# A change to a kernel

A Trainium2 kernel in raw Bass for eight cores. Each change is traced through the code before it is run; then its result is given, and at the end why.

## The inputs

From the reference program:

~~~python
D_MODEL = 1024
BATCH = 16
SEQ = 2048
DEPTH = 1
D_MIX = D_MODEL
D_CONV = D_MIX // 2
CONV_WIDTH = 31
D_POOL = D_MIX - D_CONV
POOL_WINDOWS = (2, 4, 8, 16)
POOL_GROUPS = len(POOL_WINDOWS)
POOL_GROUP_DIM = D_POOL // POOL_GROUPS
D_IN = 2 * D_CONV + D_POOL
N_MEM = 256
XATTN_HEADS = 4
XATTN_HEAD_DIM = D_MODEL // XATTN_HEADS
D_FF = 2816
FFN_CONV_WIDTH = 3
EPS = 1e-6
def setup_inputs(seed: int = 0) -> dict:
    key = jax.random.key(seed)
    ks = jax.random.split(key, 24)
    f32 = jnp.float32
    def nrm(k, shape, scale):
        return jax.random.normal(k, shape, f32) * scale
    def gain(k, shape):
        return 1.0 + 0.05 * jax.random.normal(k, shape, f32)
    L = DEPTH
    return {
        "x": jax.random.normal(ks[0], (BATCH, SEQ, D_MODEL), f32),
        "mem": jax.random.normal(ks[1], (BATCH, N_MEM, D_MODEL), f32),
        "norm_mix_g": gain(ks[2], (L, D_MODEL)),
        "w_in": nrm(ks[3], (L, D_MODEL, D_IN), D_MODEL ** -0.5),
        "conv_dw_w": nrm(ks[4], (L, CONV_WIDTH, D_CONV), CONV_WIDTH ** -0.5),
        "conv_dw_b": nrm(ks[5], (L, D_CONV), 0.02),
        "conv_ln_g": gain(ks[6], (L, D_CONV)),
        "conv_ln_b": nrm(ks[7], (L, D_CONV), 0.02),
        "pool_w": nrm(ks[8], (L, POOL_GROUPS, POOL_GROUP_DIM, POOL_GROUP_DIM), POOL_GROUP_DIM ** -0.5),
        "pool_scale": gain(ks[9], (L, D_POOL)),
        "w_out": nrm(ks[10], (L, D_MIX, D_MODEL), D_MIX ** -0.5),
        "norm_xattn_g": gain(ks[11], (L, D_MODEL)),
        "norm_mem_g": gain(ks[12], (L, D_MODEL)),
        "w_q": nrm(ks[13], (L, D_MODEL, D_MODEL), D_MODEL ** -0.5),
        "w_kv": nrm(ks[14], (L, D_MODEL, 2 * D_MODEL), D_MODEL ** -0.5),
        "w_o": nrm(ks[15], (L, D_MODEL, D_MODEL), D_MODEL ** -0.5),
        "norm_ffn_g": gain(ks[16], (L, D_MODEL)),
        "w_up": nrm(ks[17], (L, D_MODEL, 2 * D_FF), D_MODEL ** -0.5),
        "ffn_dw_w": nrm(ks[18], (L, FFN_CONV_WIDTH, 2 * D_FF), FFN_CONV_WIDTH ** -0.5),
        "ffn_dw_b": nrm(ks[19], (L, 2 * D_FF), 0.02),
        "w_down": nrm(ks[20], (L, D_FF, D_MODEL), D_FF ** -0.5),
        "norm_final_g": gain(ks[21], (D_MODEL,)),
    }
~~~

## The kernel

This version passes the check below. Parts that the changes do not touch are left out, as marked.

~~~python
import numpy as np
from contextlib import ExitStack
import concourse.bass as bass
import concourse.mybir as mybir
from concourse.bass_utils import run_bass_kernel_spmd
F32 = mybir.dt.float32
BF16 = mybir.dt.bfloat16
I32 = mybir.dt.int32
AF = mybir.ActivationFunctionType
ALU = mybir.AluOpType
AX = mybir.AxisListType
NCORES = 8
NSEQ = 2
D = 1024
KD = 8
SEQ = 2048
BT = 512
NB = NSEQ * SEQ // BT
BPS = SEQ // BT
NTILE = NB * 4
NMEM = 256
DFF = 2816
NFF = DFF // 128
CW = 31
NJ = 9
EPS = 1e-6
WRING = 6
DOWN_AT = (1, 4, 7, 10, 13, 16, 19, 21)
T3_AT = (8, 11, 14, 17)
V_GMIX, V_GX, V_GMEM, V_GFFN = 0, 8, 16, 24
V_CB, V_LNG, V_LNB, V_PSC = 32, 48, 64, 80
V_FW = 84
V_FB = V_FW + 44 * 3
V_CW = V_FB + 44
V_N = V_CW + 16 * NJ * 4
class Sig:
    def __init__(self, sem, table, first):
        self.sem = sem
        self.n = 0
        self.table = table
        self.first = first
    def ev(self, key, by=1):
        self.n += by
        self.table[key] = self.n
        return self.sem, by
    def at(self, key):
        return self.sem, (self.table.get(key, 1) if self.first else self.table[key])
def build_program():
    tables = {}
    emit_program(tables, True)
    return emit_program(tables, False)
def emit_program(tables, first):
    nc = bass.Bass("TRN2", target_bir_lowering=False)
    dx = nc.dram_tensor("x", [NSEQ, SEQ, D], F32, kind="ExternalInput").ap()
    dmem = nc.dram_tensor("mem", [NSEQ, NMEM, D], F32, kind="ExternalInput").ap()
    dvec = nc.dram_tensor("vecs", [128, V_N], F32, kind="ExternalInput").ap()
    dgfin = nc.dram_tensor("gfinb", [128, D], F32, kind="ExternalInput").ap()
    dw_in = nc.dram_tensor("w_in", [128, 12, KD, 128], F32, kind="ExternalInput").ap()
    dpoolw = nc.dram_tensor("pool_w", [128, 4, 128], F32, kind="ExternalInput").ap()
    dw_out = nc.dram_tensor("w_out", [128, KD, D], F32, kind="ExternalInput").ap()
    dw_qt = nc.dram_tensor("w_qt", [128, KD, D], F32, kind="ExternalInput").ap()
    dw_k = nc.dram_tensor("w_k", [128, KD, D], F32, kind="ExternalInput").ap()
    dw_v = nc.dram_tensor("w_v", [128, KD, D], F32, kind="ExternalInput").ap()
    dw_o = nc.dram_tensor("w_o", [128, KD, D], F32, kind="ExternalInput").ap()
    dw_up = nc.dram_tensor("w_up", [NFF * 128, 2 * D], F32, kind="ExternalInput").ap()
    dw_down = nc.dram_tensor("w_down", [128, NFF, D], F32, kind="ExternalInput").ap()
    dx1 = nc.dram_tensor("x1", [NSEQ, SEQ, D], F32, kind="Internal").ap()
    dx2 = nc.dram_tensor("x2", [NSEQ, SEQ, D], F32, kind="Internal").ap()
    dwub = nc.dram_tensor("wub", [NFF * 128, 2 * D], BF16, kind="Internal").ap()
    dout = nc.dram_tensor("out", [NSEQ, SEQ, D], F32, kind="ExternalOutput").ap()
    with ExitStack() as st:
# ... lines 72 to 74 left out
        def alloc(shape, dt, at):
            sz = 2 if dt == BF16 else 4
            for s_ in shape[1:]:
                sz *= s_
            off = at[0]
            at[0] += (sz + 31) // 32 * 32
            assert at[0] <= top, ("SBUF overflow", at[0] - top)
            nalloc[0] += 1
            return nc.alloc_sbuf_tensor_at("t%d" % nalloc[0], list(shape), dt, offset=off)
# ... lines 84 to 86 left out
        vecs = alloc([128, V_N], F32, cur)
        gx16 = alloc([128, KD], F32, cur)
        invc = alloc([128, 4, 4, 4], F32, cur)
        fH = alloc([128, 2, 44, 2], F32, cur)
# ... lines 91 to 106 left out
        w_in = alloc([128, 12, KD, 128], BF16, o)
        hT = alloc([128, 2, KD, BT], BF16, o)
        th = alloc([128, 2, BT], F32, o)
        glT = alloc([128, 4, BT], BF16, o)
        xin = alloc([128, 4, D], F32, o)
        upT = alloc([128, 4, 4, 132], F32, o)
        tmp = alloc([128, 2, 4, 132], F32, o)
        identf = tmp[:, 0, :, :].rearrange("p a b -> p (a b)")[:, 0:128]
        mask = tmp[:, 1, 0, 0:32]
        lst = alloc([128, 4, 128], F32, o)
        assert o[0] <= C0
        o = [C0]
        convw = alloc([128, 16, NJ * 4, 32], BF16, o)
        Z = alloc([128, 2, 16, 136], BF16, o)
# ... lines 121 to 133 left out
        KT = alloc([128, KD, BT], BF16, o)
        A = alloc([128, 2, KD, D], BF16, o)
# ... lines 136 to 139 left out
        VT = alloc([128, KD, BT], BF16, o)
        o = [F0]
        VW = alloc([128, 2, KD, D], BF16, o)
# ... lines 143 to 148 left out
        o = [C0]
        wdn = alloc([128, NFF, D], BF16, o)
        assert o[0] <= F0
        o = [F0]
        act1 = alloc([128, NFF, BT], BF16, o)
        Ub = alloc([128, 2, 2, 514], F32, o)
        assert o[0] <= G0
        o = [G0]
        wup = alloc([128, WRING, KD, 2, 128], BF16, o)
        P = alloc([128, 2, 4, NMEM], BF16, o)
        PT = alloc([128, 2, KD, 128], BF16, o)
        gfinb = alloc([128, D], F32, [G0 + 24576])
        actT = [act0, act1]
        ptb = [st.enter_context(nc.psum_tensor("ptb%d" % i, [128, 1024], BF16)) for i in range(2)]
        pmb = [st.enter_context(nc.psum_tensor("pmb%d" % i, [128, 512], F32)) for i in range(6)]
        def sig(name):
            return Sig(st.enter_context(nc.semaphore("s_" + name)), tables.setdefault(name, {}), first)
        cst, cwd, cwv, dgx = sig("cst"), sig("cwd"), sig("cwv"), sig("dgx")
        d_vec, d_pw, d_gf = sig("d_vec"), sig("d_pw"), sig("d_gf")
        d_win = [sig("d_win%d" % i) for i in range(6)]
        d_wout, d_wk, d_wqt, d_wv, d_wo, d_wdn = sig("d_wout"), sig("d_wk"), sig("d_wqt"), sig("d_wv"), sig("d_wo"), sig("d_wdn")
        d_wub = sig("d_wub")
        d_xin = [sig("d_xin%d" % i) for i in range(4)]
        d_xr = [sig("d_xr%d" % i) for i in range(4)]
        d_st = [sig("d_st%d" % i) for i in range(4)]
        d_xb = [sig("d_xb%d" % i) for i in range(8)]
        d_sb = [sig("d_sb%d" % i) for i in range(8)]
        d_wup = [sig("d_wup%d" % i) for i in range(WRING)]
        d_Z, d_y = [sig("d_Z0"), sig("d_Z1")], sig("d_y")
        nr, sq, rv, hn, tr, te = sig("nr"), sig("sq"), sig("rv"), sig("hn"), sig("tr"), sig("te")
        m_gate, th_, m_val, glu, m_pool, ucp = sig("m_gate"), sig("th"), sig("m_val"), sig("glu"), sig("m_pool"), sig("ucp")
        ptree, pled, zhal, uhal = sig("ptree"), sig("pled"), sig("zhal"), sig("uhal")
        m_conv, hc_, hsq_, lred, m_stat, lsm = sig("m_conv"), sig("hc"), sig("hsq"), sig("lred"), sig("m_stat"), sig("lsm")
        lap, lap2, yln, m_pp, psc, m_wout, xw = sig("lap"), sig("lap2"), sig("yln"), sig("m_pp"), sig("psc"), sig("m_wout"), sig("xw")
        m_k, kte, m_a, ate, m_vt, vte, m_vw, vwe = [sig(n) for n in ("m_k", "kte", "m_a", "ate", "m_vt", "vte", "m_vw", "vwe")]
        kted, ated, vted, vwed = [sig(n) for n in ("kted", "ated", "vted", "vwed")]
        m_s, smax, sneg, pex, srec, psl, m_pt, pte, m_o, xo = [sig(n) for n in ("m_s", "smax", "sneg", "pex", "srec", "psl", "m_pt", "pte", "m_o", "xo")]
        m_up, fhs, fu, fa, fc1, fc2, fsi, fgt, m_dn, xd, fin = [sig(n) for n in ("m_up", "fhs", "fu", "fa", "fc1", "fc2", "fsi", "fgt", "m_dn", "xd", "fin")]
        PB = {}
        TB = {}
        def vcol(c0, n=1):
            return vecs[:, c0:c0 + n]
        def rcol(ph, t):
            return ("mix", "att", "ffn", "fin").index(ph) * 32 + t if ph != "mem" else 128 + t
        def mix_rows(d, b, i):
            r0 = (b % BPS) * BT
            return d[b // BPS, r0:r0 + BT, :].rearrange("(m p) n -> p m n", p=4)[i]
        def rows(d, t):
            r0 = (t % (SEQ // 128)) * 128
            return d[t // (SEQ // 128), r0:r0 + 128, :]
        def tensor(e):
# ... lines 200 to 202 left out
            def bank(key, sg, done):
                i = ring[0] % 6
                ring[0] += 1
                if i in hold:
                    e.wait_ge(*hold[i][0].at(hold[i][1]))
                hold[i] = (sg, done)
                PB[key] = pmb[i]
                return pmb[i]
            def tbank(key, sg):
                i = ring[1] % 2
                ring[1] += 1
                if i in thold:
                    e.wait_ge(*thold[i][0].at(thold[i][1]))
                thold[i] = (sg, key)
                TB[key] = ptb[i]
                return ptb[i]
            def mms(out, pairs):
                n = len(pairs)
                for i, (l, r) in enumerate(pairs):
                    ins = e.matmul(out, lhsT=l, rhs=r, start=(i == 0), stop=(i == n - 1))
                return ins
            def transposes(ph, t):
                key = (ph, t)
                e.wait_ge(*hn.at(key))
                tb = tbank(key, te)
                for k in range(KD):
                    ins = e.transpose(out=tb[:, k * 128:(k + 1) * 128], in_=hb[:, t % 2, k * 128:(k + 1) * 128], identity=ident[:])
                ins.then_inc(*tr.ev(key))
            def stage1(b):
                e.wait_ge(*te.at(("mix", b * 4 + 3)))
                h = hT[:, b % 2]
                for c in range(4):
                    if b == 0:
                        e.wait_ge(*d_win[c].at(0))
                    bk = bank(("gate", b, c), th_, (b, c))
                    mms(bk[:], [(w_in[:, 2 * c, k, :], h[:, k, :]) for k in range(KD)]).then_inc(*m_gate.ev((b, c)))
                    bk = bank(("val", b, c), glu, (b, c))
                    mms(bk[:], [(w_in[:, 2 * c + 1, k, :], h[:, k, :]) for k in range(KD)]).then_inc(*m_val.ev((b, c)))
                    if b + 1 < NB:
                        transposes("mix", (b + 1) * 4 + c)
                for g in range(4):
                    if b == 0 and g % 2 == 0:
                        e.wait_ge(*d_win[4 + g // 2].at(0))
                    bk = bank(("pool", b, g), ucp, (b, g))
                    mms(bk[:], [(w_in[:, 8 + g, k, :], h[:, k, :]) for k in range(KD)]).then_inc(*m_pool.ev((b, g)))
            def poolproj(b):
                if b == 0:
                    e.wait_ge(*d_pw.at(0))
                for g in range(4):
                    e.wait_ge(*pled.at((b, g)))
                    bk = bank(("pp", b, g), psc, (b, g))
                    mms(bk[:], [(poolw[:, g, :], plT[b % 2][:, g, :])]).then_inc(*m_pp.ev((b, g)))
            def conv(b):
                if b == 0:
                    e.wait_ge(*cwd.at("all"))
                    e.wait_ge(*cwv.at("all"))
                e.wait_ge(*d_Z[b % 2].at(b))
                e.wait_ge(*zhal.at(b))
                for q in range(4):
                    bk = bank(("conv", b, q), hc_, (b, q))
                    for k in range(4):
                        ct = q * 4 + k
                        for j in range(NJ):
                            ins = e.matmul(bk[:, k * 128:(k + 1) * 128], lhsT=convw[:, ct, j * 4:(j + 1) * 4, :].rearrange("p q c -> p (q c)"),
                                           rhs=Z[:, b % 2, ct, 8 - j:136 - j], start=(j == 0), stop=(j == NJ - 1))
                    ins.then_inc(*m_conv.ev((b, q)))
            def stat(b):
                e.wait_ge(*lred.at((b, 1)))
                bk = bank(("stat", b), lsm, (b, 2))
                e.matmul(bk[:, 0:256], lhsT=blk[:], rhs=lsum[:].rearrange("p a m -> p (a m)"), start=True, stop=True).then_inc(*m_stat.ev(b))
            def wout(b, g):
                if g == 0:
                    if b == 0:
                        e.wait_ge(*d_wout.at(0))
                    e.wait_ge(*psc.at((b, 3)))
                    e.wait_ge(*d_y.at(b))
                i, hf = g // 2, g % 2
                bk = bank(("wout", b, g), xw, (b, g))
                mms(bk[:], [(yT[:, k, i * 128:(i + 1) * 128], w_out[:, k, hf * 512:(hf + 1) * 512]) for k in range(KD)]).then_inc(*m_wout.ev((b, g)))
            def keys():
                e.wait_ge(*te.at(("mem", 3)))
                e.wait_ge(*d_wk.at(0))
                for c in range(KD):
                    bk = bank(("k", c), kted if c % 2 else kte, c)
                    mms(bk[:], [(wk[:, k, c * 128:(c + 1) * 128], memT[:, k, :]) for k in range(KD)]).then_inc(*m_k.ev(c))
            def fold_q():
                e.wait_ge(*d_wqt.at(0))
                for h in range(4):
                    e.wait_ge(*kte.at(2 * h))
                    e.wait_ge(*kted.at(2 * h + 1))
                    for k in range(KD):
                        bk = bank(("a", h, k), ated if k % 2 else ate, (h, k))
                        mms(bk[:], [(wqt[:, 2 * h + cc, k * 128:(k + 1) * 128], KT[:, 2 * h + cc, :]) for cc in range(2)]).then_inc(*m_a.ev((h, k)))
            def values():
                e.wait_ge(*d_wv.at(0))
                for c in range(KD):
                    bk = bank(("vt", c), vted if c % 2 else vte, c)
                    mms(bk[:], [(wv[:, k, c * 128:(c + 1) * 128], memT[:, k, :]) for k in range(KD)]).then_inc(*m_vt.ev(c))
            def fold_o():
                e.wait_ge(*d_wo.at(0))
                e.wait_ge(*vte.at(6))
                e.wait_ge(*vted.at(7))
                for s in range(2):
                    for kk in range(KD):
                        h, kc = kk // 2, kk % 2
                        for hf in range(2):
                            bk = bank(("vw", s, kk, hf), vwed if hf else vwe, (s, kk))
                            mms(bk[:], [(VT[:, 2 * h + cc, s * 256 + kc * 128:s * 256 + (kc + 1) * 128], wo[:, 2 * h + cc, hf * 512:(hf + 1) * 512])
                                        for cc in range(2)]).then_inc(*m_vw.ev((s, kk, hf)))
            def scores(t):
                b, i = t // 4, t % 4
                s = b // BPS
                if t == 0:
                    e.wait_ge(*ate.at((3, 6)))
                    e.wait_ge(*ated.at((3, 7)))
                e.wait_ge(*te.at(("att", t)))
                for hf in range(2):
                    bk = bank(("s", t, hf), pex, (t, 2 * hf + 1))
                    mms(bk[:], [(hT2[:, b % 2, k, i * 128:(i + 1) * 128], A[:, s, k, hf * 512:(hf + 1) * 512]) for k in range(KD)]).then_inc(*m_s.ev((t, hf)))
            def probs_t(t):
                e.wait_ge(*psl.at(t))
                tb = tbank(("pt", t), pte)
                for kk in range(KD):
                    h, kc = kk // 2, kk % 2
                    ins = e.transpose(out=tb[:, kk * 128:(kk + 1) * 128], in_=P[:, t % 2, h, kc * 128:(kc + 1) * 128], identity=ident[:])
                ins.then_inc(*m_pt.ev(t))
            def att_out(t):
                s = t // (NTILE // 2)
                if t == 0:
                    e.wait_ge(*vwe.at((1, 7)))
                    e.wait_ge(*vwed.at((1, 7)))
                e.wait_ge(*pte.at(("pt", t)))
                for hf in range(2):
                    bk = bank(("o", t, hf), xo, (t, hf))
                    mms(bk[:], [(PT[:, t % 2, kk, :], VW[:, s, kk, hf * 512:(hf + 1) * 512]) for kk in range(KD)]).then_inc(*m_o.ev((t, hf)))
            def up(b, j):
                n = b * NFF + j
                e.wait_ge(*d_wup[n % WRING].at(n))
                for xi in range(2):
                    bk = bank(("up", b, j, xi), fa, (b, j, xi))
                    mms(bk[:], [(wup[:, n % WRING, k, xi, :], hT2[:, b % 2, k, :]) for k in range(KD)]).then_inc(*m_up.ev((b, j, xi)))
            def down(b, g):
                if g == 0:
                    if b == 0:
                        e.wait_ge(*d_wdn.at(0))
                    e.wait_ge(*fgt.at((b, NFF - 1)))
                i, hf = g // 2, g % 2
                bk = bank(("dn", b, g), xd, (b, g))
                mms(bk[:], [(actT[b % 2][:, j, i * 128:(i + 1) * 128], wdn[:, j, hf * 512:(hf + 1) * 512]) for j in range(NFF)]).then_inc(*m_dn.ev((b, g)))
            e.wait_ge(*cst.at("all"))
            for i in range(4):
                transposes("mix", i)
# ... lines 355 to 398 left out
        def scalar(e):
            hblast = {}
            jklast = []
            def square(ph, t, src):
                c = rcol(ph, t)
                if jklast:
                    e.wait_ge(*sq.at(jklast.pop()))
                e.activation(out=jk[:], in_=src, func=AF.Square, scale=1.0 / 32.0, accum_out=ssb[:, c:c + 1]).then_inc(*sq.ev((ph, t)))
                jklast.append((ph, t))
            def normed(ph, t, src):
                c = rcol(ph, t)
                e.wait_ge(*rv.at((ph, t)))
                if t % 2 in hblast:
                    e.wait_ge(*tr.at(hblast[t % 2]))
                e.activation(out=hb[:, t % 2, :], in_=src, func=AF.Copy, scale=rstd[:, c:c + 1]).then_inc(*hn.ev((ph, t)))
                hblast[t % 2] = (ph, t)
            def tanh(b, c):
                if c >= 2 or b:
                    e.wait_ge(*glu.at((b, c - 2) if c >= 2 else (b - 1, c + 2)))
                e.wait_ge(*m_gate.at((b, c)))
                e.activation(out=th[:, c % 2, :], in_=PB["gate", b, c][:], func=AF.Tanh, scale=0.5).then_inc(*th_.ev((b, c)))
            def upool(b, g):
                e.wait_ge(*m_pool.at((b, g)))
                if b:
                    e.wait_ge(*pled.at((b - 1, g)))
                    e.wait_ge(*uhal.at(b))
                e.copy(out=upT[:, g, :, 4:132], in_=PB["pool", b, g][:].rearrange("p (a m) -> p a m", a=4)).then_inc(*ucp.ev((b, g)))
            def conv_sq(b, h):
                e.wait_ge(*hc_.at((b, 2 * h + 1)))
                if b:
                    e.wait_ge(*lred.at((b - 1, 1)))
                e.activation(out=hsq[:, 8 * h:8 * h + 8, :], in_=hc[:, 8 * h:8 * h + 8, :], func=AF.Square).then_inc(*hsq_.ev((b, h)))
            def pscale(b):
                if b:
                    e.wait_ge(*m_wout.at((b - 1, 7)))
                for g in range(4):
                    e.wait_ge(*m_pp.at((b, g)))
                    e.activation(out=yT[:, 4 + g, :], in_=PB["pp", b, g][:], func=AF.Copy, scale=vcol(V_PSC + g)).then_inc(*psc.ev((b, g)))
            def silu(b):
                if b:
                    e.wait_ge(*d_y.at(b - 1))
                for ct in range(16):
                    if ct % 8 == 0:
                        e.wait_ge(*lap2.at((b, ct // 8)))
                    ins = e.activation(out=ysl[:, ct, :], in_=hc[:, ct, :], func=AF.Silu, scale=vcol(V_LNG + ct), bias=vcol(V_LNB + ct))
                    if ct % 4 == 3:
                        ins.then_inc(*yln.ev((b, ct // 4)))
            def exps(t):
                for h in range(4):
                    if h == 0:
                        e.wait_ge(*sneg.at(t))
                        if t >= 2:
                            e.wait_ge(*m_pt.at(t - 2))
                        if t >= 4:
                            e.wait_ge(*srec.at(t - 4))
                    e.activation(out=P[:, t % 2, h, :], in_=PB["s", t, h // 2][:, (h % 2) * 256:(h % 2) * 256 + 256], func=AF.Exp,
                                 bias=smx[:, t % 4, h:h + 1], accum_out=ssm[:, t % 4, h:h + 1]).then_inc(*pex.ev((t, h)))
            def probs_out(t):
                e.wait_ge(*m_pt.at(t))
                if t >= 2:
                    e.wait_ge(*m_o.at((t - 2, 1)))
                e.copy(out=PT[:, t % 2].rearrange("p k q -> p (k q)"), in_=TB["pt", t][:]).then_inc(*pte.ev(("pt", t)))
            def up_out(b, j, xi):
# ... lines 462 to 464 left out
                U = Ub[:, n % 2, xi, :]
                key = (b, j, xi)
                if n >= 2:
                    e.wait_ge(*fgt.at(((n - 2) // NFF, (n - 2) % NFF)))
                    e.wait_ge(*fc2.at(((n - 2) // NFF, (n - 2) % NFF, xi)))
                e.wait_ge(*m_up.at(key))
                if b % BPS != BPS - 1:
                    e.copy(out=fH[:, (b + 1) % 2, ch, :], in_=bk[:, 510:512]).then_inc(*fhs.ev((b, ch)))
                if b % BPS == 0:
                    e.activation(out=U[:, 0:2], in_=vecs[:, 0:2], func=AF.Copy, scale=0.0)
                else:
                    e.wait_ge(*fhs.at((b - 1, ch)))
                    e.copy(out=U[:, 0:2], in_=fH[:, b % 2, ch, :])
                e.copy(out=U[:, 2:514], in_=bk[:]).then_inc(*fu.ev(key))
                e.activation(out=aGV[:, n % 2, xi, :], in_=bk[:], func=AF.Identity, scale=vcol(V_FW + ch * 3 + 2),
                             bias=vcol(V_FB + ch)).then_inc(*fa.ev(key))
            def gate_silu(n):
                b, j = n // NFF, n % NFF
                e.wait_ge(*fc2.at((b, j, 0)))
                e.activation(out=aGV[:, n % 2, 0, :], in_=aGV[:, n % 2, 0, :], func=AF.Silu).then_inc(*fsi.ev((b, j)))
            for b in range(2):
                for i in range(4):
                    t = b * 4 + i
                    e.wait_ge(*d_xin[i].at(("mix", t)))
                    square("mix", t, xin[:, i, :])
                if b == 0:
                    for i in range(4):
                        normed("mix", i, xin[:, i, :])
            e.wait_ge(*d_vec.at(0))
            for it in range(NB + 2):
                for c in range(4):
                    if it + 1 < NB:
                        normed("mix", (it + 1) * 4 + c, xin[:, c, :])
                    if it < NB:
                        tanh(it, c)
                for g in range(4):
                    if it < NB:
                        upool(it, g)
                if it == NB:
                    for i in range(4):
                        normed("mem", i, xin[:, i, :])
                if 1 <= it <= NB:
                    conv_sq(it - 1, 0)
                    conv_sq(it - 1, 1)
                for i in range(4):
                    if it + 2 < NB:
                        e.wait_ge(*d_xin[i].at(("mix", (it + 2) * 4 + i)))
                        square("mix", (it + 2) * 4 + i, xin[:, i, :])
                    elif it + 2 == NB:
                        e.wait_ge(*d_xin[i].at(("mem", i)))
                        square("mem", i, xin[:, i, :])
                if 1 <= it <= NB:
                    pscale(it - 1)
                    silu(it - 1)
            for c in range(0, KD, 2):
                e.wait_ge(*m_k.at(c))
                e.copy(out=KT[:, c, :], in_=PB["k", c][:]).then_inc(*kte.ev(c))
            e.wait_ge(*dgx.at(0))
            for h in range(4):
                for k in range(0, KD, 2):
                    e.wait_ge(*m_a.at((h, k)))
                    e.activation(out=A[:, :, k, h * 256:(h + 1) * 256], in_=PB["a", h, k][:].rearrange("p (s n) -> p s n", s=2),
                                 func=AF.Copy, scale=gx16[:, k:k + 1]).then_inc(*ate.ev((h, k)))
            for c in range(0, KD, 2):
                e.wait_ge(*m_vt.at(c))
# ... lines 530 to 536 left out
            for t in range(5):
                e.wait_ge(*d_xb[t].at(("att", t)))
                square("att", t, xb[:, t, :])
            for t in range(4):
                normed("att", t, xb[:, t, :])
            for t in range(NTILE):
                exps(t)
                if t + 4 < NTILE:
                    normed("att", t + 4, xb[:, (t + 4) % 8, :])
                if t + 5 < NTILE:
                    e.wait_ge(*d_xb[(t + 5) % 8].at(("att", t + 5)))
                    square("att", t + 5, xb[:, (t + 5) % 8, :])
                probs_out(t)
            for i in range(4):
                e.wait_ge(*d_xb[i].at(("ffn", i)))
                square("ffn", i, xb[:, i, :])
            for i in range(4):
                normed("ffn", i, xb[:, i, :])
            for b in range(NB):
                for j in range(NFF):
# ... lines 557 to 561 left out
                    if b + 1 < NB:
                        if j in (2, 3, 4, 5):
                            t = (b + 1) * 4 + j - 2
                            e.wait_ge(*d_xb[t % 4].at(("ffn", t)))
                            square("ffn", t, xb[:, t % 4, :])
                        if j + 1 in T3_AT:
                            t = (b + 1) * 4 + T3_AT.index(j + 1)
                            normed("ffn", t, xb[:, t % 4, :])
                    if b and j in DOWN_AT and DOWN_AT.index(j) % 2:
                        i = DOWN_AT.index(j) // 2
                        e.wait_ge(*xd.at((b - 1, 2 * i + 1)))
                        square("fin", (b - 1) * 4 + i, xb[:, 4 + i, :])
            gate_silu(NB * NFF - 1)
            for i in range(4):
                e.wait_ge(*xd.at((NB - 1, 2 * i + 1)))
                square("fin", (NB - 1) * 4 + i, xb[:, 4 + i, :])
        def vector(e):
            def rsqrt(key, x, y, t):
                e.tensor_scalar(out=x, in0=x, scalar1=0.0, scalar2=EPS, op0=ALU.max, op1=ALU.add).then_inc(*nr.ev((key, "x")))
                e.wait_ge(*nr.at((key, "x")))
                e.tensor_scalar(out=t.bitcast(I32), in0=x.bitcast(I32), scalar1=1, scalar2=None, op0=ALU.logical_shift_right).then_inc(*nr.ev((key, "half")))
                e.wait_ge(*nr.at((key, "half")))
                e.tensor_scalar(out=y.bitcast(I32), in0=t.bitcast(I32), scalar1=-1, scalar2=0x5F3759DF, op0=ALU.mult, op1=ALU.add).then_inc(*nr.ev((key, "seed")))
                e.wait_ge(*nr.at((key, "seed")))
                for i in range(3):
                    e.tensor_tensor(out=t, in0=y, in1=y, op=ALU.mult).then_inc(*nr.ev((key, i, "yy")))
                    e.wait_ge(*nr.at((key, i, "yy")))
                    e.scalar_tensor_tensor(out=t, in0=t, scalar=-0.5, in1=x, op0=ALU.mult, op1=ALU.mult).then_inc(*nr.ev((key, i, "xyy")))
                    e.wait_ge(*nr.at((key, i, "xyy")))
                    ins = e.scalar_tensor_tensor(out=y, in0=t, scalar=1.5, in1=y, op0=ALU.add, op1=ALU.mult)
# ... lines 592 to 594 left out
                return ins
            def root(ph, t0, n):
                c = rcol(ph, t0)
                e.wait_ge(*sq.at((ph, t0 + n - 1)))
                rsqrt((ph, t0), ssb[:, c:c + n], rstd[:, c:c + n], nrt[:, c:c + n]).then_inc(*rv.ev((ph, t0)))
                for i in range(1, n):
                    rv.table[ph, t0 + i] = rv.table[ph, t0]
            def evict(ph, t, dst, gcol):
                e.wait_ge(*tr.at((ph, t)))
                src = TB[ph, t][:].rearrange("p (k t) -> p k t", k=KD)
                if gcol is None:
                    e.tensor_copy(dst, src).then_inc(*te.ev((ph, t)))
                else:
                    e.tensor_tensor(out=dst, in0=src, in1=vecs[:, gcol:gcol + KD].unsqueeze(2).to_broadcast([128, KD, 128]),
                                    op=ALU.mult).then_inc(*te.ev((ph, t)))
            def table(ct):
                e.tensor_tensor(out=convw[:, ct], in0=mask.unsqueeze(1).to_broadcast([128, NJ * 4, 32]),
                                in1=vcol(V_CW + ct * NJ * 4, NJ * 4).unsqueeze(2).to_broadcast([128, NJ * 4, 32]),
                                op=ALU.mult).then_inc(*cwv.ev(ct if ct < 15 else "all"))
            def glu_out(b, c):
                e.wait_ge(*th_.at((b, c)))
                e.wait_ge(*m_val.at((b, c)))
                if b and c == 0:
                    e.wait_ge(*d_Z[(b - 1) % 2].at(b - 1))
                e.scalar_tensor_tensor(out=glT[:, c, :], in0=th[:, c % 2, :], scalar=1.0, in1=PB["val", b, c][:],
                                       op0=ALU.add, op1=ALU.mult).then_inc(*glu.ev((b, c)))
            def conv_out(b, q):
                e.wait_ge(*m_conv.at((b, q)))
                if b:
                    e.wait_ge(*yln.at((b - 1, q)))
                e.tensor_tensor(out=hc[:, q * 4:q * 4 + 4, :], in0=PB["conv", b, q][:].rearrange("p (k m) -> p k m", k=4),
                                in1=vcol(V_CB + q * 4, 4).unsqueeze(2).to_broadcast([128, 4, 128]), op=ALU.add).then_inc(*hc_.ev((b, q)))
            def reduce(b, a):
                if a == 0:
                    e.wait_ge(*hc_.at((b, 3)))
                    if b:
                        e.wait_ge(*m_stat.at(b - 1))
                else:
                    e.wait_ge(*hsq_.at((b, 1)))
                src = hsq if a else hc
                e.tensor_reduce(out=lsum[:, a, :], in_=src[:].rearrange("p c m -> p m c"), axis=AX.X, op=ALU.add).then_inc(*lred.ev((b, a)))
            def lnstat(b, step):
                bk = PB["stat", b]
                if step == 0:
# ... lines 639 to 642 left out
                    e.wait_ge(*lsm.at((b, 0)))
                    e.tensor_tensor(out=lst[:, 1, :], in0=lst[:, 0, :], in1=lst[:, 0, :], op=ALU.mult).then_inc(*lsm.ev((b, 1)))
                else:
                    e.wait_ge(*lsm.at((b, 1)))
                    e.tensor_tensor(out=lst[:, 1, :], in0=bk[:, 128:256], in1=lst[:, 1, :], op=ALU.subtract).then_inc(*lsm.ev((b, 2)))
                    e.wait_ge(*lsm.at((b, 2)))
                    rsqrt(("ln", b), lst[:, 1, :], lst[:, 2, :], lst[:, 3, :]).then_inc(*lsm.ev((b, 3)))
            def lnapply(b, h):
                v = hc[:, 8 * h:8 * h + 8, :]
                e.tensor_tensor(out=v, in0=v, in1=lst[:, 0, :].unsqueeze(1).to_broadcast([128, 8, 128]), op=ALU.subtract).then_inc(*lap.ev((b, h)))
                e.wait_ge(*lap.at((b, h)))
                e.wait_ge(*lsm.at((b, 3)))
                e.tensor_tensor(out=v, in0=v, in1=lst[:, 2, :].unsqueeze(1).to_broadcast([128, 8, 128]), op=ALU.mult).then_inc(*lap2.ev((b, h)))
            def add(sg, done, key, dst):
                e.wait_ge(*sg.at(key[1:]))
                e.tensor_tensor(out=dst, in0=PB[key][:], in1=dst, op=ALU.add).then_inc(*done.ev(key[1:]))
            def wout_add(b, g):
                i, hf = g // 2, g % 2
                if hf == 0:
                    e.wait_ge(*d_xr[i].at((b, i)))
                add(m_wout, xw, ("wout", b, g), xr[:, i, hf * 512:(hf + 1) * 512])
            def softmax(t):
                for hf in range(2):
                    e.wait_ge(*m_s.at((t, hf)))
                    if t >= 4 and hf == 0:
                        e.wait_ge(*pex.at((t - 4, 3)))
                    e.tensor_reduce(out=smx[:, t % 4, 2 * hf:2 * hf + 2], in_=PB["s", t, hf][:].rearrange("p (h n) -> p h n", h=2),
                                    axis=AX.X, op=ALU.max, negate=True).then_inc(*(sneg if hf else smax).ev(t))
            def probs_scale(t):
                e.wait_ge(*pex.at((t, 3)))
                e.reciprocal(out=ssm[:, t % 4, :], in_=ssm[:, t % 4, :]).then_inc(*srec.ev(t))
                e.wait_ge(*srec.at(t))
                for h in range(4):
                    ins = e.tensor_scalar(out=P[:, t % 2, h, :], in0=P[:, t % 2, h, :], scalar1=ssm[:, t % 4, h:h + 1], scalar2=None, op0=ALU.mult)
                ins.then_inc(*psl.ev(t))
            def att_add(t):
                for hf in range(2):
                    add(m_o, xo, ("o", t, hf), xb[:, t % 8, hf * 512:(hf + 1) * 512])
            def taps(b, j, xi):
                n = b * NFF + j
                ch = j + xi * NFF
                a = aGV[:, n % 2, xi, :]
                U = Ub[:, n % 2, xi, :]
                key = (b, j, xi)
                e.wait_ge(*fa.at(key))
                e.scalar_tensor_tensor(out=a, in0=U[:, 1:513], scalar=vcol(V_FW + ch * 3 + 1), in1=a,
                                       op0=ALU.mult, op1=ALU.add).then_inc(*fc1.ev(key))
                e.wait_ge(*fc1.at(key))
                e.scalar_tensor_tensor(out=a, in0=U[:, 0:512], scalar=vcol(V_FW + ch * 3 + 0), in1=a,
                                       op0=ALU.mult, op1=ALU.add).then_inc(*fc2.ev(key))
            def gate_mul(n):
                b, j = n // NFF, n % NFF
                if b >= 2 and j == 0:
                    e.wait_ge(*m_dn.at((b - 2, 7)))
                e.wait_ge(*fc2.at((b, j, 1)))
                e.wait_ge(*fsi.at((b, j)))
                e.tensor_tensor(out=actT[b % 2][:, j, :], in0=aGV[:, n % 2, 0, :], in1=aGV[:, n % 2, 1, :], op=ALU.mult).then_inc(*fgt.ev((b, j)))
            def down_add(b, g):
                i, hf = g // 2, g % 2
                if hf == 0:
                    e.wait_ge(*d_xb[4 + i].at(("res", b * 4 + i)))
                add(m_dn, xd, ("dn", b, g), xb[:, 4 + i, hf * 512:(hf + 1) * 512])
            def final(b, i):
                t = b * 4 + i
                root("fin", t, 1)
                if t == 0:
                    e.wait_ge(*d_gf.at(0))
                e.wait_ge(*rv.at(("fin", t)))
                c = rcol("fin", t)
                e.scalar_tensor_tensor(out=xb[:, 4 + i, :], in0=xb[:, 4 + i, :], scalar=rstd[:, c:c + 1], in1=gfinb[:],
                                       op0=ALU.mult, op1=ALU.mult).then_inc(*fin.ev((b, i)))
            e.wait_ge(*d_vec.at(0))
            e.wait_ge(*cst.at("all"))
            e.tensor_scalar(out=gx16[:], in0=vcol(V_GX, KD), scalar1=1.0 / 16.0, scalar2=None, op0=ALU.mult).then_inc(*dgx.ev(0))
            e.wait_ge(*cst.at("mask"))
            for b in range(2):
                root("mix", b * 4, 4)
                if b == 0:
                    for i in range(4):
                        evict("mix", i, hT[:, 0, :, i * 128:(i + 1) * 128], V_GMIX)
            for it in range(NB + 2):
                if it < NB:
                    for c in range(4):
                        glu_out(it, c)
                        if it == 0:
                            table(8 + 2 * c)
                            table(9 + 2 * c)
                        if it + 1 < NB:
                            evict("mix", (it + 1) * 4 + c, hT[:, (it + 1) % 2, :, c * 128:(c + 1) * 128], V_GMIX)
                if it == NB:
                    for i in range(4):
                        evict("mem", i, memT[:, :, i * 128:(i + 1) * 128], V_GMEM)
                if 1 <= it <= NB:
                    for q in range(4):
                        conv_out(it - 1, q)
                    reduce(it - 1, 0)
                if it == NB + 1:
                    for c in range(1, KD, 2):
                        e.wait_ge(*m_k.at(c))
                        e.tensor_copy(KT[:, c, :], PB["k", c][:]).then_inc(*kted.ev(c))
                for g in range(8):
                    if it >= 2:
                        wout_add(it - 2, g)
                    if 1 <= it <= NB:
                        if g == 1:
                            reduce(it - 1, 1)
                        if g == 4:
# ... lines 750 to 756 left out
                if it + 2 < NB:
                    root("mix", (it + 2) * 4, 4)
                elif it + 2 == NB:
                    root("mem", 0, 4)
            for h in range(4):
                for k in range(1, KD, 2):
                    e.wait_ge(*m_a.at((h, k)))
                    e.tensor_scalar(out=A[:, :, k, h * 256:(h + 1) * 256], in0=PB["a", h, k][:].rearrange("p (s n) -> p s n", s=2),
                                    scalar1=gx16[:, k:k + 1], scalar2=None, op0=ALU.mult).then_inc(*ated.ev((h, k)))
            for c in range(1, KD, 2):
                e.wait_ge(*m_vt.at(c))
# ... lines 768 to 774 left out
            for t in range(5):
                root("att", t, 1)
            for t in range(4):
                evict("att", t, hT2[:, 0, :, t * 128:(t + 1) * 128], None)
            softmax(0)
            for t in range(NTILE):
# ... lines 781 to 785 left out
                if t + 4 < NTILE:
                    b, i = (t + 4) // 4, t % 4
                    evict("att", t + 4, hT2[:, b % 2, :, i * 128:(i + 1) * 128], None)
                if t + 5 < NTILE:
                    root("att", t + 5, 1)
            att_add(NTILE - 1)
            for i in range(4):
                root("ffn", i, 1)
            for i in range(4):
                evict("ffn", i, hT2[:, 0, :, i * 128:(i + 1) * 128], V_GFFN)
            for b in range(NB):
                for j in range(NFF):
# ... lines 798 to 819 left out
        def gpsimd(e):
            def tree(b):
                for g in range(4):
# ... lines 823 to 827 left out
                    if g or b:
                        e.wait_ge(*pled.at((b, g - 1) if g else (b - 1, 3)))
                    a, z = tmp[:, 0], tmp[:, 1]
                    e.tensor_tensor(out=a[:, 1:4, :], in0=u[:, 1:4, :], in1=u[:, 0:3, :], op=ALU.add)
# ... lines 832 to 838 left out
                    for lvl in range(2, g + 1):
# ... lines 840 to 843 left out
                        a, z = z, a
                    head = 4 if b % BPS == 0 else 0
                    e.tensor_scalar(out=z[:, :, 4 + head:132], in0=a[:, :, 4 + head:132], scalar1=1.0 / w, scalar2=None, op0=ALU.mult)
                    if head:
                        e.tensor_tensor(out=z[:, :, 4:8], in0=a[:, :, 4:8], in1=invc[:, g], op=ALU.mult)
                    e.engine_nop().then_inc(*ptree.ev((b, g, "mean")))
                    e.wait_ge(*ptree.at((b, g, "mean")))
# ... lines 851 to 860 left out
            def halo(b):
                if b >= 2:
                    e.wait_ge(*m_conv.at((b - 2, 3)))
                if b % BPS == 0:
                    e.memset(Z[:, b % 2, :, 0:8], 0.0).then_inc(*zhal.ev(b))
                else:
                    e.wait_ge(*d_Z[(b - 1) % 2].at(b - 1))
                    e.tensor_copy(Z[:, b % 2, :, 0:8], Z[:, (b - 1) % 2, :, 128:136]).then_inc(*zhal.ev(b))
            def load_win(i):
                e.dma_start(out=w_in[:, 2 * i:2 * i + 2], in_=dw_in[:, 2 * i:2 * i + 2]).then_inc(*d_win[i].ev(0, 16))
            load_win(0)
            e.memset(identf, 0.0).then_inc(*cst.ev("zero"))
            e.wait_ge(*cst.at("zero"))
            e.affine_select(out=identf, in_=identf, compare_op=ALU.not_equal, fill=1.0, base=0, pattern=[[-1, 128]],
                            channel_multiplier=1).then_inc(*cst.ev("sel"))
            e.wait_ge(*cst.at("sel"))
            e.tensor_copy(ident[:], identf).then_inc(*cst.ev("ident"))
            load_win(1)
            e.memset(blk[:], 0.0).then_inc(*cst.ev("blk0"))
            e.wait_ge(*cst.at("blk0"))
            for p in range(4):
                e.memset(blk[p * 32:(p + 1) * 32, p * 32:(p + 1) * 32], 1.0 / 512.0).then_inc(*cst.ev(("blk", p) if p < 3 else "all"))
                e.wait_ge(*cst.at(("blk", p) if p < 3 else "all"))
            load_win(2)
            e.tensor_tensor(out=mask, in0=identf[:, 0:32], in1=identf[:, 32:64], op=ALU.add).then_inc(*cst.ev("m0"))
            e.wait_ge(*cst.at("m0"))
            e.tensor_tensor(out=mask, in0=mask, in1=identf[:, 64:96], op=ALU.add).then_inc(*cst.ev("m1"))
            e.wait_ge(*cst.at("m1"))
            e.tensor_tensor(out=mask, in0=mask, in1=identf[:, 96:128], op=ALU.add).then_inc(*cst.ev("m2"))
            e.wait_ge(*cst.at("m2"))
            e.tensor_scalar(out=mask, in0=mask, scalar1=0.5, scalar2=None, op0=ALU.mult).then_inc(*cst.ev("mask"))
            for i in range(3, 6):
                load_win(i)
            e.dma_start(out=poolw[:], in_=dpoolw).then_inc(*d_pw.ev(0, 16))
            e.dma_start(out=w_out[:], in_=dw_out).then_inc(*d_wout.ev(0, 16))
            e.wait_ge(*cst.at("mask"))
            e.wait_ge(*d_vec.at(0))
            for ct in range(8):
                e.tensor_tensor(out=convw[:, ct], in0=mask.unsqueeze(1).to_broadcast([128, NJ * 4, 32]),
                                in1=vcol(V_CW + ct * NJ * 4, NJ * 4).unsqueeze(2).to_broadcast([128, NJ * 4, 32]),
                                op=ALU.mult).then_inc(*cwd.ev(ct if ct < 7 else "all"))
            e.memset(upT[:, :, :, 0:4], 0.0).then_inc(*uhal.ev(0))
            for g in range(4):
                w = 2 << g
                e.memset(invc[:, g], 1.0 / w).then_inc(*cst.ev(("invc", g)))
                e.wait_ge(*cst.at(("invc", g)))
                for t in range(w - 1):
                    ins = e.memset(invc[:, g, t % 4, t // 4:t // 4 + 1], 1.0 / (t + 1))
                ins.then_inc(*cst.ev(("head", g)))
            e.wait_ge(*cst.at(("head", 3)))
            e.wait_ge(*cwv.at("all"))
            e.wait_ge(*cwd.at("all"))
            for it in range(NB):
                tree(it)
                halo(it)
# ... lines 916 to 926 left out
        def sync(e):
            def load_mix(b, i):
                e.dma_start(out=xin[:, i, :], in_=mix_rows(dx, b, i)).then_inc(*d_xin[i].ev(("mix", b * 4 + i), 16))
            def load_wup(n):
                j = n % NFF
                e.dma_start(out=wup[:, n % WRING].rearrange("p k x c -> p (k x c)"), in_=dwub[j * 128:(j + 1) * 128]).then_inc(*d_wup[n % WRING].ev(n, 16))
            def load_att(t):
                if t >= 8:
                    e.wait_ge(*d_sb[t % 8].at(t - 8))
                for i in range(4):
                    if t % 4 == 0:
                        e.wait_ge(*d_st[i].at((t // 4, i)))
                e.dma_start(out=xb[:, t % 8, :], in_=rows(dx1, t)).then_inc(*d_xb[t % 8].ev(("att", t), 16))
            def load_ffn(t):
                e.wait_ge(*d_sb[t % 8].at(t))
                if t >= 4:
                    e.wait_ge(*hn.at(("ffn", t - 4)))
                else:
                    e.wait_ge(*d_sb[t].at(24 + t))
                e.dma_start(out=xb[:, t % 4, :], in_=rows(dx2, t)).then_inc(*d_xb[t % 4].ev(("ffn", t), 16))
            def load_res(b, i):
                e.wait_ge(*d_sb[4 + i].at(("out", b - 1) if b else 28 + i))
                e.dma_start(out=xb[:, 4 + i, :], in_=rows(dx2, b * 4 + i)).then_inc(*d_xb[4 + i].ev(("res", b * 4 + i), 16))
            def store_out(b, i):
                e.wait_ge(*fin.at((b, i)))
                e.dma_start(out=rows(dout, b * 4 + i), in_=xb[:, 4 + i, :]).then_inc(*d_sb[4 + i].ev(("out", b), 16))
            for i in range(4):
                load_mix(0, i)
            e.dma_start(out=vecs[:], in_=dvec).then_inc(*d_vec.ev(0, 16))
            for i in range(4):
                e.wait_ge(*hn.at(("mix", i)))
                load_mix(1, i)
            for it in range(NB + 2):
                for i in range(4):
                    if it + 2 < NB:
                        e.wait_ge(*hn.at(("mix", (it + 1) * 4 + i)))
                        load_mix(it + 2, i)
                    elif it + 2 == NB:
                        e.wait_ge(*hn.at(("mix", (NB - 1) * 4 + i)))
                        e.dma_start(out=xin[:, i, :], in_=dmem[i // 2, (i % 2) * 128:(i % 2) * 128 + 128, :]).then_inc(*d_xin[i].ev(("mem", i), 16))
                if it < NB:
                    e.wait_ge(*glu.at((it, 3)))
                    if it >= 2:
                        e.wait_ge(*m_conv.at((it - 2, 3)))
                        e.wait_ge(*zhal.at(it - 1))
                    for p in range(4):
                        for q in range(4):
# ... lines 974 to 1006 left out
            e.wait_ge(*m_pt.at(NTILE - 1))
            e.dma_start(out=gfinb[:], in_=dgfin).then_inc(*d_gf.ev(0, 16))
            for i in range(4):
                load_res(0, i)
# ... lines 1011 to 1043 left out
    def fm(v, n):
        return np.asarray(v, np.float32).reshape(n, 128).T
    def quarters(v):
        a = np.asarray(v, np.float32).reshape(4, 4, 32).transpose(2, 1, 0).reshape(32, 16)
        return np.concatenate([a] * 4, axis=0)
    def rows128(w):
        w = np.asarray(w, np.float32)
        return f(w.reshape(-1, 128, w.shape[1]).transpose(1, 0, 2))
# ... lines 1052 to 1101 left out
~~~

## The check

Each version is built for the chip and then run in the instruction-level simulator with its race detector on. The run must end, and the outputs must be finite and agree with the reference within bounds. A version can fail by a data race, a semaphore race, a deadlock, NaN or inf, wrong values, a read of memory that it has not written, or a refusal by the build. The simulator fills memory that was never written with NaN and refuses most reads of bytes that still belong to an earlier tile. The race detector takes semaphore waits and drains, with what follows from them, as order. Queue order serves between TensorE's matmuls and transposes, except in the row-tile case below; on another engine it does not order a compute instruction's write after an earlier compute instruction's read, whatever the distance. It also counts as data races, when nothing orders them, two engines on one PSUM bank and 32-partition quadrant, reads included; two matmuls from different row tiles of one tiling mode into one bank and quadrant; and two Pool instructions in which different Q7 cores both read or both write the same 16 partitions, the cores being counted from each operand's start partition. A wait on an engine's compute instruction covers its earlier compute instructions. Most reads of SBUF or PSUM bytes last written under another tensor's name are refused, padding included.

## Change 1, to the kernel above

~~~diff
--- before.py
+++ after.py
@@ -238,13 +238,13 @@
                     mms(bk[:], [(w_in[:, 2 * c, k, :], h[:, k, :]) for k in range(KD)]).then_inc(*m_gate.ev((b, c)))
                     bk = bank(("val", b, c), glu, (b, c))
                     mms(bk[:], [(w_in[:, 2 * c + 1, k, :], h[:, k, :]) for k in range(KD)]).then_inc(*m_val.ev((b, c)))
-                    if b + 1 < NB:
-                        transposes("mix", (b + 1) * 4 + c)
                 for g in range(4):
                     if b == 0 and g % 2 == 0:
                         e.wait_ge(*d_win[4 + g // 2].at(0))
                     bk = bank(("pool", b, g), ucp, (b, g))
                     mms(bk[:], [(w_in[:, 8 + g, k, :], h[:, k, :]) for k in range(KD)]).then_inc(*m_pool.ev((b, g)))
+                    if b + 1 < NB:
+                        transposes("mix", (b + 1) * 4 + g)
             def poolproj(b):
                 if b == 0:
                     e.wait_ge(*d_pw.at(0))
@@ -482,23 +482,22 @@
                 b, j = n // NFF, n % NFF
                 e.wait_ge(*fc2.at((b, j, 0)))
                 e.activation(out=aGV[:, n % 2, 0, :], in_=aGV[:, n % 2, 0, :], func=AF.Silu).then_inc(*fsi.ev((b, j)))
-            for b in range(2):
-                for i in range(4):
-                    t = b * 4 + i
-                    e.wait_ge(*d_xin[i].at(("mix", t)))
-                    square("mix", t, xin[:, i, :])
-                if b == 0:
-                    for i in range(4):
-                        normed("mix", i, xin[:, i, :])
-            e.wait_ge(*d_vec.at(0))
+            for t in range(8):
+                e.wait_ge(*d_xin[t % 4].at(("mix", t)))
+                square("mix", t, xin[:, t % 4, :])
+                if 1 <= t <= 3:
+                    normed("mix", t - 1, xin[:, t - 1, :])
+                if t == 3:
+                    normed("mix", 3, xin[:, 3, :])
+            e.wait_ge(*d_vec.at("gains"))
+            e.wait_ge(*d_vec.at("all"))
             for it in range(NB + 2):
-                for c in range(4):
-                    if it + 1 < NB:
-                        normed("mix", (it + 1) * 4 + c, xin[:, c, :])
-                    if it < NB:
+                if it < NB:
+                    for c in range(4):
                         tanh(it, c)
-                for g in range(4):
-                    if it < NB:
+                    for g in range(4):
+                        if it + 1 < NB:
+                            normed("mix", (it + 1) * 4 + g, xin[:, g, :])
                         upool(it, g)
                 if it == NB:
                     for i in range(4):
@@ -711,15 +710,17 @@
                 c = rcol("fin", t)
                 e.scalar_tensor_tensor(out=xb[:, 4 + i, :], in0=xb[:, 4 + i, :], scalar=rstd[:, c:c + 1], in1=gfinb[:],
                                        op0=ALU.mult, op1=ALU.mult).then_inc(*fin.ev((b, i)))
-            e.wait_ge(*d_vec.at(0))
-            e.wait_ge(*cst.at("all"))
+            for i in range(4):
+                root("mix", i, 1)
+                if i == 0:
+                    e.wait_ge(*d_vec.at("gains"))
+                    e.wait_ge(*cst.at("mask"))
+                else:
+                    evict("mix", i - 1, hT[:, 0, :, (i - 1) * 128:i * 128], V_GMIX)
+            evict("mix", 3, hT[:, 0, :, 384:512], V_GMIX)
             e.tensor_scalar(out=gx16[:], in0=vcol(V_GX, KD), scalar1=1.0 / 16.0, scalar2=None, op0=ALU.mult).then_inc(*dgx.ev(0))
-            e.wait_ge(*cst.at("mask"))
-            for b in range(2):
-                root("mix", b * 4, 4)
-                if b == 0:
-                    for i in range(4):
-                        evict("mix", i, hT[:, 0, :, i * 128:(i + 1) * 128], V_GMIX)
+            e.wait_ge(*d_vec.at("all"))
+            root("mix", 4, 4)
             for it in range(NB + 2):
                 if it < NB:
                     for c in range(4):
@@ -727,8 +728,9 @@
                         if it == 0:
                             table(8 + 2 * c)
                             table(9 + 2 * c)
-                        if it + 1 < NB:
-                            evict("mix", (it + 1) * 4 + c, hT[:, (it + 1) % 2, :, c * 128:(c + 1) * 128], V_GMIX)
+                    if it + 1 < NB:
+                        for i in range(4):
+                            evict("mix", (it + 1) * 4 + i, hT[:, (it + 1) % 2, :, i * 128:(i + 1) * 128], V_GMIX)
                 if it == NB:
                     for i in range(4):
                         evict("mem", i, memT[:, :, i * 128:(i + 1) * 128], V_GMEM)
@@ -891,10 +893,11 @@
             e.tensor_scalar(out=mask, in0=mask, scalar1=0.5, scalar2=None, op0=ALU.mult).then_inc(*cst.ev("mask"))
             for i in range(3, 6):
                 load_win(i)
+            e.wait_ge(*cst.at("mask"))
+            e.wait_ge(*rv.at(("mix", 3)))
             e.dma_start(out=poolw[:], in_=dpoolw).then_inc(*d_pw.ev(0, 16))
             e.dma_start(out=w_out[:], in_=dw_out).then_inc(*d_wout.ev(0, 16))
-            e.wait_ge(*cst.at("mask"))
-            e.wait_ge(*d_vec.at(0))
+            e.wait_ge(*d_vec.at("all"))
             for ct in range(8):
                 e.tensor_tensor(out=convw[:, ct], in0=mask.unsqueeze(1).to_broadcast([128, NJ * 4, 32]),
                                 in1=vcol(V_CW + ct * NJ * 4, NJ * 4).unsqueeze(2).to_broadcast([128, NJ * 4, 32]),
@@ -950,9 +953,11 @@
             def store_out(b, i):
                 e.wait_ge(*fin.at((b, i)))
                 e.dma_start(out=rows(dout, b * 4 + i), in_=xb[:, 4 + i, :]).then_inc(*d_sb[4 + i].ev(("out", b), 16))
-            for i in range(4):
+            load_mix(0, 0)
+            e.dma_start(out=vecs[:, 0:V_FW], in_=dvec[:, 0:V_FW]).then_inc(*d_vec.ev("gains", 16))
+            for i in range(1, 4):
                 load_mix(0, i)
-            e.dma_start(out=vecs[:], in_=dvec).then_inc(*d_vec.ev(0, 16))
+            e.dma_start(out=vecs[:, V_FW:V_N], in_=dvec[:, V_FW:V_N]).then_inc(*d_vec.ev("all", 16))
             for i in range(4):
                 e.wait_ge(*hn.at(("mix", i)))
                 load_mix(1, i)
~~~

### Trace

**Step 1. The hunks in order.**
- `stage1`: `transposes("mix", (b+1)*4+c)` moves from the gate/val loop to the pool loop (`ptb`, `tr`, `hn`, `te`).
- `scalar` prologue: squares and `normed` interleave per tile; `d_vec.at(0)` becomes waits on `"gains"` and `"all"`.
- `scalar` main loop: four `tanh`, then `normed` and `upool` in pairs.
- `vector` prologue: `root("mix", i, 1)` for four tiles, with evictions one behind; `cst.at("all")` gives way to `cst.at("mask")`; `d_vec` is waited for twice.
- `vector` main loop: four evictions after four `glu_out`.
- `gpsimd`: a new wait on `rv.at(("mix", 3))` before the `poolw` load; `d_vec.at("all")`.
- `sync`: the `vecs` load becomes two DMAs, columns 0:84 and 84:V_N, both on `d_vec`.

**Step 2. Transposes in `stage1`.** For b=0, pool 0 is followed by transposes of tile 4, then pool 1 and tile 5, and so on. Tile 4 needs `hn` of 4, which scalar gives in `normed` before `upool(0, 0)`. That `normed` waits `tr` of tile 2, already issued in the prologue. `tbank` for tile 6 waits `te` of tile 4, which vector evicts after `glu_out(0, 3)`; that needs only the gate and val matmuls issued earlier. Can pool 1 be stuck on a bank? The twelve banks of a block go round a ring of 6, so within the block pool g meets entry 8+g-6, a gate or val bank, freed by `th_` or `glu`. No bank wait there depends on a pool eviction of the same block. No cycle appears on the printed lines.

The tile that is overwritten is `hT[(b+1) % 2]`, last read by `stage1(b-1)`. `evict` waits `tr` of the new tile. TensorE matmuls complete in program order by the Trainium skill's TensorE page, so that `tr` covers the older reads. At b=NB-1 the guard `b + 1 < NB` omits the transposes, matching scalar and vector.

**Step 3. Scalar prologue.** The order is square 0, square 1, normed 0, square 2, normed 1, square 3, normed 2, normed 3, then squares 4 to 7. Normed 0 waits `rv` of 0, given by vector `root("mix", 0, 1)` on `sq` of 0. Normed 2 waits `tr` of 0, which needs `hn` of 0 and `cst.at("all")`. Normed 3 needs `rv` of 3; vector first does root 1, evict 0, root 2, evict 1, then root 3, whose `sq` of 3 is incremented before normed 2. Evict 1 needs `tr` of 1, whose `hn` precedes square 3. Square 4 waits the reload of `xin[0]`, issued by sync after `hn` of 0. These close without a cycle.

**Step 4. Scalar main loop, middle trip it=3.** Four `tanh`, then normed 16 and upool 0, normed 17 and upool 1, and so on. Normed 18 waits `tr` of 16, issued after pool 0. `upool` keeps its waits on `pled` and `uhal`. Sync's `load_mix(it + 2, i)` still waits `hn` of `(it+1)*4+i`, and the squares of it+2 follow the normed calls. The dropped `if it + 1 < NB` outside `if it < NB` loses nothing, since the former implies the latter.

**Step 5. Vector and Pool.** Does `cst.at("mask")` cover the removed `cst.at("all")`? `"all"` is incremented earlier on Pool and Pool itself waits for it before the mask steps, so yes. The four roots write separate `ssb`, `rstd` and `nrt` columns. `gx16` reads columns 8:16, inside 0:84. `table` reads `V_CW` columns after `d_vec.at("all")`. The Pool wait on `rv` of 3 needs vector past evict 1, which needs `"mask"` and `"all"`, both earlier on Pool; `load_win` also precedes it. No cycle here.

The lines inside `rsqrt` and the tensor main loop are partly left out and are not guessed at.

**Step 6. `d_vec`, by values.** `load_mix(0, 0)`, then
`e.dma_start(out=vecs[:, 0:V_FW], ...).then_inc(*d_vec.ev("gains", 16))`
makes `"gains"` 16. Next come three `load_mix(0, i)`, which contain no wait, then
`e.dma_start(out=vecs[:, V_FW:V_N], ...).then_inc(*d_vec.ev("all", 16))`
makes `"all"` 32. The first wait on the sync queue, `hn.at(("mix", 0))`, stands after the second DMA. Both DMAs are therefore in flight on one semaphore.

Vector executes `wait_ge(d_vec, 16)` at i=0, and scalar does the same before its wait for 32. Which increments can meet 16? The Trainium skill's DMA page states that a DMA posts its 16 in parts as engines finish, that completion is not FIFO per issuing engine, and that two DMAs in flight on one semaphore let the first threshold pass on the second's increments. Thus 16 may come wholly or partly from the `"all"` load.

**Step 7. Does another wait close it?** It would take an order making the second DMA issue only after vector's wait for 16, or after the first DMA landed. Nothing on sync waits between them. Vector's wait follows `root("mix", 0, 1)`, which depends on `d_xin[0]`; that says nothing of the gains load. `evict("mix", 0, ...)` then reads `vecs[:, 0:8]`. The waits for 32 are sound, since both loads must finish.

The old code had a single DMA on `d_vec`, and the six `w_in` pieces each have their own `d_win`, so this sharing with an intermediate wait is new. On `d_xin[i]` successive loads are separated by `hn`, which follows the consumer's wait.

**Step 8. Weighing.** The reorderings of steps 2 to 5 close. The open fault is the wait for `"gains"` at 16, which increments of either of two unordered DMAs can meet. It lies in the prologue on every schedule, independent of timing. The read of `vecs[:, 0:8]` comes later than the wait itself. The forecast is a semaphore race on `d_vec`.

Verdict before the run: it fails with a semaphore race (chance of passing: 5 in 100).

### Result

The version failed with a semaphore race.

~~~text
SemaphoreRace: DVE (I-15196) waits for semaphore $104 s_d_vec >= 16, which can be met by SP (I-22019) (incremented it to 16) and also by SP (I-22023) (incremented it to 32): on hardware the wait may pass after either.
~~~

## Trying a fix

Step 6 found this fault. The DVE wait for s_d_vec >= 16 is its `"gains"` wait; SP (I-22019) is the load of columns 0:84 (to 16), SP (I-22023) the `"all"` load (to 32). The gains load needs its own semaphore, waited for by vector and scalar; a wait between the loads would hold the sync queue.

~~~diff
--- before.py
+++ after.py
@@ -165,5 +165,5 @@
             return Sig(st.enter_context(nc.semaphore("s_" + name)), tables.setdefault(name, {}), first)
         cst, cwd, cwv, dgx = sig("cst"), sig("cwd"), sig("cwv"), sig("dgx")
-        d_vec, d_pw, d_gf = sig("d_vec"), sig("d_pw"), sig("d_gf")
+        d_vec, d_gn, d_pw, d_gf = sig("d_vec"), sig("d_gn"), sig("d_pw"), sig("d_gf")
         d_win = [sig("d_win%d" % i) for i in range(6)]
         d_wout, d_wk, d_wqt, d_wv, d_wo, d_wdn = sig("d_wout"), sig("d_wk"), sig("d_wqt"), sig("d_wv"), sig("d_wo"), sig("d_wdn")
@@ -490,5 +490,5 @@
                 if t == 3:
                     normed("mix", 3, xin[:, 3, :])
-            e.wait_ge(*d_vec.at("gains"))
+            e.wait_ge(*d_gn.at("gains"))
             e.wait_ge(*d_vec.at("all"))
             for it in range(NB + 2):
@@ -714,5 +714,5 @@
                 root("mix", i, 1)
                 if i == 0:
-                    e.wait_ge(*d_vec.at("gains"))
+                    e.wait_ge(*d_gn.at("gains"))
                     e.wait_ge(*cst.at("mask"))
                 else:
@@ -955,5 +955,5 @@
                 e.dma_start(out=rows(dout, b * 4 + i), in_=xb[:, 4 + i, :]).then_inc(*d_sb[4 + i].ev(("out", b), 16))
             load_mix(0, 0)
-            e.dma_start(out=vecs[:, 0:V_FW], in_=dvec[:, 0:V_FW]).then_inc(*d_vec.ev("gains", 16))
+            e.dma_start(out=vecs[:, 0:V_FW], in_=dvec[:, 0:V_FW]).then_inc(*d_gn.ev("gains", 16))
             for i in range(1, 4):
                 load_mix(0, i)
~~~

Each load now has its own semaphore, and each wait for 16 can be met only by its own load. The count of `"all"` no longer includes the load of columns 0:84, but scalar and vector wait for both, and Pool's printed reads of `vecs` are `V_CW` columns; its wait on `rv` of tile 3 also follows vector's gains wait. One more semaphore should fit. The main risk is a second fault in the reordered loops, behind left-out lines; none shows in the printed ones. Chance of passing: 90 in 100.

The patched version passed the check.

The pass confirms that separate semaphores remove the reported race and that no second fault shows in the simulator; the patched version was not run on a chip. It cures the fault: the full 16 of the gains load now stands for that load alone. It gives up no part of the change and costs one semaphore. Pool's read of columns from `V_CW` needs only the second load.

## Why change 1 failed

The deciding rule is in the message and in the Trainium skill's DMA page: with two DMAs in flight on one semaphore, the later one's early increments can fill the first one's count. On a chip too, by that page, vector's wait for 16 could pass before the gains load has landed. Not run on a chip. Before the change, a single `vecs` DMA on `d_vec` protected these lines.

The trace in hindsight. The forecast was right. Step 6 decided it, and step 7 rightly found no order that closes the wait for 16.

Step 2's ring count holds when recounted: 8+g-6 gives entries 2 and 3, the gate and val banks of c=1, for g=0 and 1, and entries 4 and 5, those of c=2, for g=2 and 3.

Step 5 set aside the left-out lines of `rsqrt` and of the tensor loop. The patched version keeps the reorderings of steps 2 to 5 and passes, so their doubts about deadlock are settled for the simulator.

To carry over. When two DMAs share a semaphore, as after one load is split into two, check whether any wait uses the first one's count. Where nothing else shows the waiting engine that the first load has landed, that wait is sound only if the second one's increments are ordered after the wait or after the first one's increments; otherwise only the full total is a sound threshold.
